# A change to a kernel

A Trainium2 kernel in Tile for eight cores. Each change is traced through the code before it is run; then its result is given, and at the end why.

## The reference

~~~python
import math
import jax, jax.numpy as jnp
from jax import lax
import numpy as np
D_MODEL = 1024
BATCH = 1
SEQ = 1024
DEPTH = 2
N_MIXERS = 2
HEAD_DIM = 64
N_HEADS = D_MODEL // HEAD_DIM
Q_BLOCK = 128
CONV_WIDTH = 31
CONV_INNER = D_MODEL
FFN_DIM = 2816
FFN_CONV_WIDTH = 3
EPS = 1e-6
N_A = (DEPTH + 1) // 2
N_B = DEPTH // 2
kernel_name = "fox_conformer_convffn_hybrid"
def rms_norm(x, g):
    xf = x.astype(jnp.float32)
    y = xf * lax.rsqrt(jnp.mean(xf * xf, axis=-1, keepdims=True) + EPS)
    return (y * g.astype(jnp.float32)).astype(x.dtype)
def causal_dwconv(x, w):
    k, c = w.shape
    return lax.conv_general_dilated(
        x, w[:, None, :].astype(x.dtype), window_strides=(1,), padding=[(k - 1, 0)],
        dimension_numbers=("NWC", "WIO", "NWC"), feature_group_count=c)
def fox_attention(h, w_in, b_f, q_g, k_g, w_o):
    b, s, d = h.shape
    proj = h @ w_in
    q = proj[..., :d].reshape(b, s, N_HEADS, HEAD_DIM)
    k = proj[..., d:2 * d].reshape(b, s, N_HEADS, HEAD_DIM)
    v = proj[..., 2 * d:3 * d].reshape(b, s, N_HEADS, HEAD_DIM)
    f_logit = (proj[..., 3 * d:] + b_f).astype(jnp.float32)
    log_f = jax.nn.log_sigmoid(f_logit)
    cum = jnp.transpose(jnp.cumsum(log_f, axis=1), (0, 2, 1))
    q = rms_norm(q, q_g).astype(jnp.float32)
    k = rms_norm(k, k_g).astype(jnp.float32)
    q = jnp.transpose(q, (0, 2, 1, 3))
    k = jnp.transpose(k, (0, 2, 1, 3))
    v = jnp.transpose(v, (0, 2, 1, 3)).astype(jnp.float32)
    scale = 1.0 / math.sqrt(HEAD_DIM)
    outs = []
    for i in range(s // Q_BLOCK):
        q0, q1 = i * Q_BLOCK, (i + 1) * Q_BLOCK
        qb = q[:, :, q0:q1]
        kb, vb = k[:, :, :q1], v[:, :, :q1]
        logits = jnp.einsum("bhqd,bhkd->bhqk", qb, kb) * scale
        logits = logits + (cum[:, :, q0:q1, None] - cum[:, :, None, :q1])
        qpos = jnp.arange(q0, q1)[:, None]
        kpos = jnp.arange(q1)[None, :]
        logits = jnp.where(kpos <= qpos, logits, -jnp.inf)
        p = jax.nn.softmax(logits, axis=-1)
        outs.append(jnp.einsum("bhqk,bhkd->bhqd", p, vb))
    o = jnp.concatenate(outs, axis=2)
    o = jnp.transpose(o, (0, 2, 1, 3)).reshape(b, s, d).astype(h.dtype)
    return o @ w_o
def conformer_conv(h, w_pw1, b_pw1, w_dw, b_dw, ln_g, w_pw2, b_pw2):
    u = h @ w_pw1 + b_pw1
    a, g = jnp.split(u, 2, axis=-1)
    u = a * jax.nn.sigmoid(g)
    u = causal_dwconv(u, w_dw) + b_dw
    u = rms_norm(u, ln_g)
    u = jax.nn.silu(u)
    return u @ w_pw2 + b_pw2
def conv_ffn(h, w_up, w_dw, b_dw, w_down):
    u = h @ w_up
    u = causal_dwconv(u, w_dw) + b_dw
    gate, val = jnp.split(u, 2, axis=-1)
    return (jax.nn.silu(gate) * val) @ w_down
def setup_float32(seed: int = 0) -> dict:
    key = jax.random.key(0)
    ks = iter(jax.random.split(key, 32))
    D, H, C, F = D_MODEL, N_HEADS, CONV_INNER, FFN_DIM
    out_scale = (2 * DEPTH) ** -0.5
    def nrm(shape, scale):
        return jax.random.normal(next(ks), shape, jnp.float32) * scale
    def gain(shape):
        return 1.0 + nrm(shape, 0.02)
    x = jax.random.normal(next(ks), (BATCH, SEQ, D), jnp.float32)
    fg_base = jnp.linspace(0.0, 4.0, H, dtype=jnp.float32)
    return {
        "x": x,
        "fox_norm_g": gain((N_A, D)),
        "fox_w_in": nrm((N_A, D, 3 * D + H), D ** -0.5),
        "fox_b_f": fg_base[None, :] + nrm((N_A, H), 0.1),
        "fox_q_g": gain((N_A, H, HEAD_DIM)),
        "fox_k_g": gain((N_A, H, HEAD_DIM)),
        "fox_w_o": nrm((N_A, D, D), D ** -0.5 * out_scale),
        "conv_norm_g": gain((N_B, D)),
        "conv_w_pw1": nrm((N_B, D, 2 * C), D ** -0.5),
        "conv_b_pw1": nrm((N_B, 2 * C), 0.02),
        "conv_w_dw": nrm((N_B, CONV_WIDTH, C), CONV_WIDTH ** -0.5),
        "conv_b_dw": nrm((N_B, C), 0.02),
        "conv_ln_g": gain((N_B, C)),
        "conv_w_pw2": nrm((N_B, C, D), C ** -0.5 * out_scale),
        "conv_b_pw2": nrm((N_B, D), 0.02),
        "ffn_norm_g": gain((DEPTH, D)),
        "ffn_w_up": nrm((DEPTH, D, 2 * F), D ** -0.5),
        "ffn_w_dw": nrm((DEPTH, FFN_CONV_WIDTH, 2 * F), FFN_CONV_WIDTH ** -0.5),
        "ffn_b_dw": nrm((DEPTH, 2 * F), 0.02),
        "ffn_w_down": nrm((DEPTH, F, D), F ** -0.5 * out_scale),
    }
def reference_float32(x, fox_norm_g, fox_w_in, fox_b_f, fox_q_g, fox_k_g, fox_w_o,
              conv_norm_g, conv_w_pw1, conv_b_pw1, conv_w_dw, conv_b_dw, conv_ln_g,
              conv_w_pw2, conv_b_pw2,
              ffn_norm_g, ffn_w_up, ffn_w_dw, ffn_b_dw, ffn_w_down):
    for i in range(DEPTH):
        j = i // N_MIXERS
        if i % N_MIXERS == 0:
            h = rms_norm(x, fox_norm_g[j])
            x = x + fox_attention(h, fox_w_in[j], fox_b_f[j], fox_q_g[j], fox_k_g[j], fox_w_o[j])
        else:
            h = rms_norm(x, conv_norm_g[j])
            x = x + conformer_conv(h, conv_w_pw1[j], conv_b_pw1[j], conv_w_dw[j], conv_b_dw[j],
                                   conv_ln_g[j], conv_w_pw2[j], conv_b_pw2[j])
        h = rms_norm(x, ffn_norm_g[i])
        x = x + conv_ffn(h, ffn_w_up[i], ffn_w_dw[i], ffn_b_dw[i], ffn_w_down[i])
    return x
_drawn_inputs = setup_float32
def setup_float32(seed=0):
    import zlib
    import numpy as np
    out = dict(_drawn_inputs(seed))
    spreads = {}
    factors = {'fox_norm_g': 7.938,
     'fox_q_g': 8.0,
     'fox_k_g': 8.0,
     'conv_norm_g': 42.18,
     'conv_b_pw1': 40.837,
     'conv_b_dw': 38.148,
     'conv_ln_g': 62.578,
     'conv_b_pw2': 22.042,
     'ffn_norm_g': 4.776,
     'ffn_b_dw': 5.086}
    for name, (base, spread) in spreads.items():
        noise = np.random.default_rng([zlib.crc32(name.encode()), seed]).standard_normal(out[name].shape)
        drawn = base * np.exp(spread * noise) if base else spread * noise
        out[name] = __import__('jax').numpy.asarray(drawn.astype(out[name].dtype))
    for name, factor in factors.items():
        out[name] = (out[name] * factor).astype(out[name].dtype)
    return out
def setup_inputs():
    return {k: jnp.asarray(v).astype(jnp.bfloat16) for k, v in setup_float32(0).items()}
def reference(**inputs):
    out = reference_float32(**{k: v.astype(jnp.float32) for k, v in inputs.items()})
    return jax.tree.map(lambda v: v.astype(jnp.bfloat16), out)
~~~

## The kernel

This version passes the check below. Parts that the changes do not touch are left out, as marked.

~~~python
from concourse import mybir
import concourse.bass as bass
from concourse.replica_groups import get_cc_xor_peer_info
from concourse.masks import make_identity, make_upper_triangular, make_causal_mask
D = mybir.dt
BF = D.bfloat16
F = D.float32
FR = D.float32r
A = mybir.ActivationFunctionType
O = mybir.AluOpType
X = mybir.AxisListType.X
EPS = 1e-6
ALL = [list(range(8))]
AX = ("core_a", "core_b", "hbm")
CW = (128, 128, 96)
def input_shard_spec():
    return {
        "fox_q_g": (None, AX, None),
        "fox_k_g": (None, AX, None),
        "fox_b_f": (None, AX),
        "conv_w_dw": (None, None, AX),
        "conv_b_dw": (None, AX),
    }
def kernel(tc, ins, outs):
# ... lines 25 to 29 left out
    def act_table(i):
        return act.add_instruction(mybir.InstLoadActFuncSet(
            name=nc.get_next_instruction_name(), act_func_set_id=i, ins=[], outs=[]))
    act_table(6)
    with tc.sbuf_pool(name="per", bufs=1) as per, tc.sbuf_pool(name="wts", bufs=1) as wts:
        idb = per.tile([128, 128], BF, name="idb")
        make_identity(nc, idb[:])
        idf = per.tile([128, 128], F, name="idf")
        make_identity(nc, idf[:])
        idr = per.tile([128, 128], FR, name="idr")
        dve.tensor_copy(idr[:], idf[:])
        onesf = per.tile([128, 128], F, name="onesf")
        dve.memset(onesf[:], 1.0)
        onesr = per.tile([128, 128], FR, name="onesr")
        dve.tensor_copy(onesr[:], onesf[:])
        onesb = per.tile([128, 1], BF, name="onesb")
        dve.memset(onesb[:], 1.0)
        dumb = per.tile([128, 512], BF, name="dumb")
        dve.memset(dumb[:], 0.0)
        def warm(bank, n, rhs=None, cols=512):
            for _ in range(n):
                pe.matmul(bank, lhsT=idb[:] if rhs is not None else dumb[:, 0:128],
                          rhs=dumb[:, 0:cols] if rhs is None else rhs, start=True, stop=True, skip_group_check=True)
        mhalf = per.tile([128, 8], F, name="mhalf")
        dve.memset(mhalf[:], -0.5)
        mask = per.tile([128, 128], BF, name="mask")
        make_causal_mask(nc, mask[:], -1e30)
        trif = per.tile([128, 128], F, name="trif")
        make_upper_triangular(nc, trif[:], 1.0)
        trir = per.tile([128, 128], FR, name="trir")
        dve.tensor_copy(trir[:], trif[:])
        xres = per.tile([128, 8, 128], F, name="xres")
        V1T = per.tile([128, 40], F, name="V1T")
        V2T = per.tile([128, 3], F, name="V2T")
        wq = per.tile([128, 32], F, name="wq")
        epsc = per.tile([128, 1], F, name="epsc")
        dve.memset(epsc[:], EPS)
        F2T = per.tile([128, 4, 3, 4], F, name="F2T")
        hb2 = per.tile([128, 1], F, name="hb2")
        oT = per.tile([128, 8, 128], BF, name="oT")
        with tc.sbuf_pool(name="p1", bufs=1, reuse_waits="tile") as p1, \
                tc.psum_pool(name="ps1", bufs=1, reuse_waits="tile") as ps:
            xb = [p1.tile([128, 1024], BF, name=f"xb{j}") for j in range(8)]
            gr = p1.tile([8, 128], BF, name="gr")
            win = p1.tile([128, 8, 386], BF, name="win")
            row = p1.tile([1, 264], BF, name="row")
            wv = ins["fox_w_in"][0].rearrange("(k p) n -> p k n", p=128)
            xown = p1.tile([128, 1024], BF, name="xown")
# ... lines 78 to 94 left out
            def load_up(l, gate=None):
                t = wts.tile([128, 2, 8, 352], BF, name=f"up{l}", tag="up")
                if gate is not None:
                    dve.tensor_copy(t[0:1, :, 0:8:4, 0], gate[0:1, 0:2, 0:2])
                wu = ins["ffn_w_up"][l].rearrange("(k p) n -> p k n", p=128)
                for g in range(2):
                    for k in range(0, 8, 4):
                        sp.dma_start(out=t[:, g, k:k + 4, :],
                                     in_=wu[:, k:k + 4, bass.ds(pid * 352 + g * 2816, 352)])
                return t
            def wd_tiles(l):
                return [wts.tile([128, n, 1024], BF, name=f"wd{l}{c}", tag=f"wd{c}") for c, n in enumerate((8, 8, 4, 2))]
# ... lines 107 to 121 left out
            def later():
# ... lines 123 to 125 left out
                wo = wts.tile([128, 8, 1024], BF, name="wo")
# ... lines 127 to 130 left out
                V1 = p1.tile([40, 128], BF, name="V1")
# ... lines 132 to 134 left out
                Wr = p1.tile([32, 128], BF, name="Wr")
# ... lines 136 to 142 left out
                V2 = p1.tile([3, 128], BF, name="V2")
# ... lines 144 to 146 left out
                F2 = p1.tile([4, 4, 352], BF, name="F2")
# ... lines 148 to 152 left out
                                     in_=ins["ffn_b_dw"][l:l + 1, bass.ds(pid * 352 + g * 2816, 352)])
                wd0 = wd_tiles(0)
                load_wd(0, wd0, [(c, 0, 8) for c in range(4)])
                pw1 = wts.tile([128, 2, 8, 128], BF, name="pw1")
                pwv = ins["conv_w_pw1"][0].rearrange("(k p) n -> p k n", p=128)
                for g in range(2):
                    sp.dma_start(out=pw1[:, g, :, :], in_=pwv[:, :, bass.ds(pid * 128 + g * 1024, 128)])
                return wo, up0, V1, Wr, V2, F2, wd0, pw1
            gT = p1.tile([128, 8], F, name="gT")
            W = p1.tile([128, 8, 386], FR, name="W")
            gg = p1.tile([128, 130], F, name="gg")
            QT = p1.tile([66, 2, 1024], FR, name="QT")
            KT = p1.tile([66, 2, 1024], FR, name="KT")
            vS = p1.tile([128, 8, 128], BF, name="vS")
            fl = p1.tile([128, 8, 2], F, name="fl")
            hl = p1.tile([128, 8, 2, 2], FR, name="hl")
            qs = [p1.tile([128, 2, 66], F, name=f"qs{j}") for j in range(3)]
            for t in qs:
                dve.memset(t[:, :, 64:66], 1.0)
            ks = p1.tile([128, 8, 2, 66], F, name="ks")
            b1 = p1.tile([128, 8], F, name="b1")
            rsx = p1.tile([128, 8], F, name="rsx")
            xT, tps, pps, pqs, sqs_, rrs, tqs = {}, {}, {}, {}, {}, {}, {}
            def pT(j):
                t = [ps.tile([128, 8, 128], BF, name="tp", tag="sm", bufs=4) for _ in range(2)]
                for k in range(8):
                    pe.transpose(t[k // 4][:, k % 4, :], xb[j][:, k * 128:(k + 1) * 128], idb[:])
                tps[j] = t
                xT[j] = p1.tile([128, 8, 128], FR, name="xT", bufs=3)
            def dT(j):
                dve.tensor_copy(xT[j][:, 0:4, :], tps[j][0][:, 0:4, :])
            def aT(j):
                act.copy(xT[j][:, 4:8, :], tps[j][1][:, 0:4, :])
            def pPP(j):
                pp = ps.tile([128, 1024], F, name="pp", tag="big", bufs=2)
                for k in range(8):
                    pe.matmul(pp[:, 0:386], lhsT=xT[j][:, k, :], rhs=W[:, k, :], start=(k == 0), stop=(k == 7))
                pps[j] = pp
            def aPQ(j):
                pqs[j] = p1.tile([128, 386], F, name="pq", bufs=3)
                act.copy(pqs[j][:], pps[j][:, 0:386])
            def gSQ(j):
                sqs_[j] = p1.tile([128, 4, 64], F, name="sq", bufs=2)
                pq = pqs[j]
                pool.tensor_tensor(sqs_[j][:].rearrange("p a b -> p (a b)"), pq[:, 0:256], pq[:, 0:256], O.mult)
            def dSS(j):
                rrs[j] = p1.tile([128, 4], F, name="rr", bufs=3)
                dve.reduce_sum(rrs[j][:], sqs_[j][:], axis=X)
            def aRR(j):
                act.activation(rrs[j][:], rrs[j][:], A.Ln, scale=1.0 / 64, bias=b1[:, j:j + 1])
                act.activation(rrs[j][:], rrs[j][:], A.Exp, scale=-0.5)
            def dQS(j):
                pq, rr, q_ = pqs[j], rrs[j], qs[j % 3]
                for h in range(2):
                    dve.scalar_tensor_tensor(q_[:, h, 0:64], pq[:, h * 64:h * 64 + 64], rr[:, h:h + 1],
                                             gg[:, h * 64:h * 64 + 64], O.mult, O.mult)
            def dFL(j):
                dve.scalar_tensor_tensor(fl[:, j, :], pqs[j][:, 384:386], rsx[:, j:j + 1], gg[:, 128:130], O.mult, O.add)
            def gKS(j):
                for h in range(2):
                    pool.tensor_scalar(ks[:, j, h, 0:64], pqs[j][:, 128 + h * 64:192 + h * 64],
                                       rrs[j][:, 2 + h:3 + h], None, O.mult)
            def aVS(j):
                act.activation(vS[:, j, :], pqs[j][:, 256:384], A.Copy, scale=rsx[:, j:j + 1])
            def pTQ(j):
                t = ps.tile([128, 512], F, name="tq", tag="sm", bufs=4)
                for h in range(2):
                    pe.transpose(t[0:66, h * 128:h * 128 + 128], qs[j % 3][:, h, :], idf[:])
                tqs[j] = t
            def aQT(j):
                act.copy(QT[:, :, j * 128:(j + 1) * 128], tqs[j][0:66, 0:256].rearrange("p (h t) -> p h t", h=2))
            ch = {}
            def cD1(g):
                f_ = fl[:, g * 4:g * 4 + 4, :]
                nm = p1.tile([128, 4, 2], F, name="nm", bufs=2)
                na = p1.tile([128, 4, 2], F, name="na", bufs=2)
                dve.tensor_scalar(nm[:], f_, 0.0, None, O.min)
                dve.scalar_tensor_tensor(na[:], nm[:], 2.0, f_, O.mult, O.subtract)
                ch[g] = (nm, na)
            def cA2(g):
                nm, na = ch[g]
                act.activation(na[:], na[:], A.Exp)
                act.activation(na[:], na[:], A.Ln, bias=1.0)
            def cD3(g):
                nm, na = ch[g]
                L = p1.tile([128, 4, 2], F, name="L", bufs=2)
                dve.tensor_tensor(L[:], na[:], nm[:], O.subtract)
                g4 = slice(4 * g, 4 * g + 4)
                dve.tensor_copy(hl[:, g4, 0, :], L[:])
                dve.tensor_tensor(hl[:, g4, 1, :], L[:], hl[:, g4, 0, :].bitcast(F), O.subtract)
            def cPm(g, pc, prev, first):
                for jp in prev:
                    a0 = max(0, jp + 1 - 4 * g)
                    pe.matmul(pc[:, 4 * a0:16].rearrange("p (a b) -> p a b", b=4), lhsT=onesr[:],
                              rhs=hl[:, jp].rearrange("p b c -> p (b c)").unsqueeze(1).to_broadcast([128, 4 - a0, 4]),
                              start=(first and jp == prev[0]), stop=(jp == 4 * g + 2), skip_group_check=True)
            def cP0(g):
                pcs[g] = ps.tile([128, 512], F, name="pc", tag="sm", bufs=4)
                if g:
                    cPm(g, pcs[g], list(range(4 * g)), True)
            pcs = {}
            def cP4(g):
                g4 = slice(4 * g, 4 * g + 4)
                if g not in pcs:
                    cP0(g)
                pc = pcs[g]
                pe.matmul(pc[:, 0:16], lhsT=trir[:], rhs=hl[:, g4].rearrange("p a b c -> p (a b c)"),
                          start=(g == 0), stop=False, skip_group_check=True)
                cPm(g, pc, list(range(4 * g, 4 * g + 3)), False)
                ch[g] = pc
            def cD5(g):
                pc = ch[g]
                g4 = slice(4 * g, 4 * g + 4)
                cu = p1.tile([128, 4, 2], F, name="cu", bufs=2)
                dve.reduce_sum(cu[:], pc[:, 0:16].rearrange("p (j s h) -> p j h s", s=2, h=2), axis=X)
                cb = p1.tile([128, 4, 2], BF, name="cb", bufs=2)
                dve.tensor_copy(cb[:], cu[:])
                dve.tensor_copy(ks[:, g4, :, 64], cb[:])
                dve.tensor_tensor(ks[:, g4, :, 65], cu[:], cb[:], O.subtract)
            tks = {}
            def pTK(j):
                t = ps.tile([128, 512], F, name="tk", tag="sm", bufs=4)
                for h in range(2):
                    pe.transpose(t[0:66, h * 128:h * 128 + 128], ks[:, j, h, :], idf[:])
                tks[j] = t
            def aKT(j):
                act.copy(KT[:, :, j * 128:(j + 1) * 128], tks[j][0:66, 0:256].rearrange("p (h t) -> p h t", h=2))
            st = {}
            le = [None]
            Ss = {}
            def pS(i, h):
                n = (i + 1) * 128
                S = ps.tile([128, 1024], F, name="S", tag="big", bufs=2)
                for c0 in range(0, n, 512):
                    c1 = min(n, c0 + 512)
                    pe.matmul(S[:, c0:c1], lhsT=QT[:, h, i * 128:(i + 1) * 128], rhs=KT[:, h, c0:c1],
                              start=True, stop=c1 < n, skip_group_check=True)
                pe.matmul(S[:, n - 128:n], lhsT=idb[:], rhs=mask[:], start=False, stop=True, skip_group_check=True)
                Ss[i, h] = S
            def dM(i, h):
                n = (i + 1) * 128
                m = p1.tile([128, 3], F, name="m", bufs=6)
                dve.reduce_max(m[:, 0:1], Ss[i, h][:, 0:n], axis=X, negate=True)
                st[i, h] = [m, None, None, None]
            def aE(i, h):
                n = (i + 1) * 128
                P = p1.tile([128, 1024], BF, name="P", bufs=4)
                m = st[i, h][0]
                le[0] = act.activation(P[:, 0:n], Ss.pop((i, h))[:, 0:n], A.Exp, bias=m[:, 0:1], scale=1.0,
                                       accum_out=m[:, 1:2])
                st[i, h][1] = P
            def pPT(i, h):
                t = ps.tile([128, 8, 128], BF, name="pt", tag="sm", bufs=4)
                for k in range(i + 1):
                    pe.transpose(t[:, k, :], st[i, h][1][:, k * 128:(k + 1) * 128], idb[:])
                st[i, h][2] = t
            def cPT(i, h):
                t = st[i, h][2]
                PT = p1.tile([128, 8, 128], BF, name="PT", bufs=3)
                (act.copy if (h == 0 and i >= 5) else dve.tensor_copy)(PT[:, 0:i + 1, :], t[:, 0:i + 1, :])
                m = st[i, h][0]
                dve.reciprocal(m[:, 2:3], m[:, 1:2])
                st[i, h][3] = PT
            pvs = {}
            def pV(i, h):
                PT = st[i, h][3]
                t = ps.tile([128, 512], F, name="pv", tag="sm", bufs=4)
                if 0 < i < 4:
                    warm(t[:, 64:512], 1, cols=448)
                for k in range(i + 1):
                    pe.matmul(t[:, 0:64], lhsT=PT[:, k, :], rhs=vS[:, k, h * 64:h * 64 + 64],
                              start=(k == 0), stop=(k == i))
                pvs[i, h] = t
            ob = {}
            def aOb(i, h):
                if h == 0:
                    ob[i] = p1.tile([128, 128], BF, name="ob", bufs=3)
                o, v, r = ob[i][:, h * 64:h * 64 + 64], pvs.pop((i, h))[:, 0:64], st[i, h][0][:, 2:3]
                if i:
                    act.activation(o, v, A.Copy, scale=r)
                else:
                    dve.tensor_scalar(o, v, r, None, O.mult)
            def aO(i):
                t2 = ps.tile([128, 8, 128], BF, name="ot", tag="sm", bufs=4)
                pe.transpose(t2[:, 0, :], ob[i][:], idb[:])
                dve.tensor_copy(oT[:, i, :], t2[:, 0, :])
            units = [(i, h) for i in (1, 2, 3, 4, 5, 6, 7, 0) for h in range(2)]
            U = len(units)
            def step(n):
                if n < U:
                    pS(*units[n])
                    dM(*units[n])
                if 4 <= n < U + 4:
                    aOb(*units[n - 4])
                if 2 <= n < U + 2:
                    pPT(*units[n - 2])
                    cPT(*units[n - 2])
                if n < U:
                    aE(*units[n])
                if 3 <= n < U + 3:
                    pV(*units[n - 3])
                if n >= 6 and n % 2 == 0:
                    aO(units[n - 6][0])
            def vecs():
                t = ps.tile([128, 8, 128], BF, name="tv", tag="sm", bufs=4)
                pe.transpose(t[:, 0, 0:40], V1[:], idb[0:40, 0:40])
                pe.transpose(t[:, 1, 0:3], V2[:], idb[0:3, 0:3])
                pe.transpose(t[:, 1, 4:36], Wr[:], idb[0:32, 0:32])
                for lg in range(4):
                    for c in range(3):
                        o_ = (lg * 3 + c) * 4
                        pe.transpose(t[0:CW[c], 2, o_:o_ + 4], F2[:, lg, c * 128:c * 128 + CW[c]], idb[0:4, 0:4])
                act.copy(V1T[:], t[:, 0, 0:40])
                act.copy(V2T[:], t[:, 1, 0:3])
                act.copy(wq[:], t[:, 1, 4:36])
                for c in range(3):
                    dve.tensor_copy(F2T[0:CW[c], :, c, :],
                                    t[0:CW[c], 2, 0:48].rearrange("p (a c b) -> p a c b", a=4, c=3)[:, :, c, :])
                act.activation(hb2[:], V2T[:, 2:3], A.Copy, scale=0.5)
                t = ps.tile([128, 8, 128], BF, name="tx", tag="sm", bufs=4)
                for k in range(8):
                    pe.transpose(t[:, k, :], xown[:, k * 128:(k + 1) * 128], idb[:])
                act.copy(xres[:], t[:])
            def ggs():
                rowf = p1.tile([1, 132], F, name="rowf")
                dve.scalar_tensor_tensor(rowf[:, 0:128], row[:, 0:128], 0.125, row[:, 128:256], O.mult, O.mult)
                dve.tensor_copy(rowf[:, 128:130], row[:, 256:258])
                pg = ps.tile([128, 512], F, name="pg", tag="sm", bufs=4)
                pe.matmul(pg[:, 0:130], lhsT=onesf[0:1, :], rhs=rowf[:, 0:130], start=True, stop=True)
                dve.tensor_copy(gg[:], pg[:, 0:130])
            E = mybir.EngineType
            jk = p1.tile([128, 1024], BF, name="jk")
            sso = p1.tile([128, 1], F, name="sso")
            ssA = p1.tile([128, 8, 1], F, name="ssA")
            ssv = ssA[:].rearrange("p a b -> p (a b)")
            def wsc(k):
                if k >= 4 and k % 2:
                    act.activation(W[:, k, :], win[:, k, :], A.Copy, scale=gT[:, k:k + 1])
                else:
                    dve.tensor_scalar(W[:, k, :], win[:, k, :], gT[:, k:k + 1], None, O.mult)
            with tc.manual_schedule(engines={E.PE, E.Activation, E.DVE, E.Pool, E.SP}):
                dm = ps.tile([128, 1024], F, name="dm", tag="big", bufs=2)
                warm(dm[:, 0:512], 9)
                tp = ps.tile([128, 8, 128], BF, name="tp", tag="sm", bufs=4)
                pe.transpose(tp[:, 0, 0:8], gr[:], idb[0:8, 0:8])
# ... lines 398 to 400 left out
                aT(0)
                warm(dm[:, 0:512], 10)
                for k in range(4):
                    wsc(k)
                for k in range(4, 8):
                    wsc(k)
                act.activation(jk[:], xown[:], A.Square, accum_out=sso[:])
                with tc.collective(replica_groups=ALL, shared_outs=[ssA[:]], sems=1) as cc:
                    inc = cc.remote_dma_broadcast_einops(ssA[:], sso[:], remote_sem=cc.sems[0], repeat="R p f -> S p R f")
                    wo, up0, V1, Wr, V2, F2, wd0, pw1 = later()
                    cc.wait_inc(cc.sems[0], inc, acquire=[ssA[:]])
                pPP(0)
                pT(1)
                dT(1)
                aT(1)
                aPQ(0)
                gSQ(0)
                pT(2)
                ggs()
                for j in range(1, 7):
                    pPP(j)
                    if j < 6:
                        pT(j + 2)
                    if j >= 3:
                        aQT(j - 3)
                    dT(j + 1)
                    aT(j + 1)
                    if j == 5:
                        cD3(0)
                    if j == 6:
                        cD5(0)
                    aPQ(j)
                    gSQ(j)
                    dSS(j - 1)
                    if j == 1:
                        dve.tensor_scalar(b1[:], ssv, EPS / 1024, EPS * EPS, O.mult, O.add)
                        act.activation(rsx[:], ssv, A.Ln, scale=1.0 / 1024, bias=epsc[:])
                        act.activation(rsx[:], rsx[:], A.Exp, scale=-0.5)
                    aRR(j - 1)
                    dQS(j - 1)
                    aVS(j - 1)
                    gKS(j - 1)
                    for jj in range(0 if j == 1 else j, j + 1):
                        dFL(jj)
                    if j == 3:
                        cD1(0)
                    if j == 4:
                        cA2(0)
                    if j >= 2:
                        pTQ(j - 2)
                    if j == 5:
                        cP4(0)
                    if j == 6:
                        for k in range(3):
                            pTK(k)
                pPP(7)
                for k in range(3):
                    aKT(k)
                dSS(6)
                aRR(6)
                aPQ(7)
                gSQ(7)
                step(0)
                dQS(6)
                dFL(7)
                cD1(1)
                aVS(6)
                gKS(6)
                pTQ(5)
                cA2(1)
                step(1)
                cD3(1)
                aQT(4)
                pTK(3)
                aKT(3)
                dSS(7)
                aRR(7)
                step(2)
                cP4(1)
                dQS(7)
                cD5(1)
                aVS(7)
                gKS(7)
                aQT(5)
                pTQ(6)
                aQT(6)
                step(3)
                pTK(4)
                aKT(4)
                pTQ(7)
                aQT(7)
                step(4)
                pTK(5)
                aKT(5)
                step(5)
                pTK(6)
                aKT(6)
                step(6)
                pTK(7)
                aKT(7)
                step(7)
                for n in range(8, U + 4):
                    step(n)
                    if n >= U + 1:
                        warm(ps.tile([128, 1024], F, name="S", tag="big", bufs=2)[:, 0:512], 2)
                    if n == 9:
                        vecs()
                aO(units[-1][0])
        tl = act_table(18)
        tc.add_manual_dep(tl.ins, le[0].ins.name,
                          mybir.DependencyInfo(mybir.DependencyClass.NoSync, mybir.DependencyReason.DATA), reason="table")
        with tc.sbuf_pool(name="p2", bufs=1, reuse_waits="tile") as p2, \
                tc.psum_pool(name="ps2", bufs=1, reuse_waits="tile") as ps:
            def peer(arm, r, x):
                return get_cc_xor_peer_info(arm.logical - arm.logical % 8 + r, x, node_id_4=arm.node_id_4)
            def bank(nm):
                return ps.tile([128, 512], F, name=nm, tag="b", bufs=8)
            pw2 = wts.tile([128, 8, 1024], BF, name="pw2", tag="wo")
            pw2v = ins["conv_w_pw2"][0].rearrange("(r p) d -> p r d", p=128)
            def a2a(src, dst):
                with tc.collective(replica_groups=ALL, shared_outs=[dst], sems=1) as cc:
                    inc = cc.remote_dma_broadcast_einops(dst, src, remote_sem=cc.sems[0],
                                                         rearrange="R p S f -> S p R f")
                    cc.wait_inc(cc.sems[0], inc, acquire=[dst])
            def rstd_diag(ss):
                v = p2.tile([128, 2], F, name="rv", bufs=2)
                dve.tensor_scalar(v[:, 0:1], ss, 1.0 / 1024, EPS, O.mult, O.add)
                pool.tensor_tensor(v[:, 1:2], v[:, 0:1], mhalf[:, 0:1], O.pow)
                dg = p2.tile([128, 128], FR, name="rdg", bufs=2)
                dve.tensor_scalar(dg[:], idf[:], v[:, 1:2], None, O.mult)
                return dg
            def rstd_mm(dg):
                pr = bank("pr")
                pe.matmul(pr[:, 0:128], lhsT=onesr[:], rhs=dg[:], start=True, stop=True)
                return pr
            def times_g(res, gcol, eng):
                t = p2.tile([128, 8, 128], F, name="resg", bufs=1)
                for m in range(8):
                    g = V1T[:, gcol + m:gcol + m + 1]
                    if eng is act:
                        act.activation(t[:, m, :], res[:, m, :], A.Copy, scale=g)
                    else:
                        eng.tensor_scalar(t[:, m, :], res[:, m, :], g, None, O.mult)
                return t
            class ResidAG:
                def __init__(self, produce, res, resg, gcol):
                    self.hx = [p2.tile([128, 8, 2, 128], BF, name=f"hx{c}", bufs=1) for c in range(4)]
                    self.R = p2.tile([128, 8, 128], F, name="Rg", bufs=1)
                    self.x = xn = p2.tile([128, 8, 128], F, name="xn", bufs=2)
                    self.ctx = tc.collective(replica_groups=ALL,
                                             shared_outs=[h[:] for h in self.hx] + [self.R[:]], sems=5)
                    cc = self.cc = self.ctx.__enter__()
                    pss = bank("pss")
                    sqs = []
                    def pmm(c):
                        for m in range(2):
                            pe.matmul(pss[:, 0:1], lhsT=sqs[c][:, m, :], rhs=onesb[:], start=(c == 0 and m == 0),
                                      stop=(c == 3 and m == 1))
                    for c in range(4):
                        b = produce(c)
                        n_ = xn[:, 2 * c:2 * c + 2, :]
                        xg = p2.tile([128, 2, 128], BF, name="xg", bufs=4)
                        for m in range(2):
                            mm = 2 * c + m
                            dve.scalar_tensor_tensor(xg[:, m, :], b[:, m * 128:(m + 1) * 128],
                                                     V1T[:, gcol + mm:gcol + mm + 1], resg[:, mm, :], O.mult, O.add)
                        dve.tensor_tensor(n_, b[:, 0:256].rearrange("p (m t) -> p m t", m=2),
                                          res[:, 2 * c:2 * c + 2, :], O.add)
                        self.inc = cc.remote_dma_broadcast_einops(
                            self.hx[c][:].rearrange("p r m t -> p r (m t)"), xg[:].rearrange("p m t -> p (m t)"),
                            remote_sem=cc.sems[c], repeat="R p f -> S p R f")
                        sq = p2.tile([128, 2, 128], BF, name="sqx", bufs=4)
                        act.activation(sq[:], n_, A.Square)
                        sqs.append(sq)
                        if c >= 2:
                            pmm(c - 2)
                    pmm(2)
                    warm(bank("wm")[:, 0:256], 6, cols=256)
                    pmm(3)
                    self.dg = rstd_diag(pss[:, 0:1])
                    self.wait(0)
                    self.wait(1)
                def wait(self, c):
                    self.cc.wait_inc(self.cc.sems[c], self.inc, acquire=[self.hx[c][:] if c < 4 else self.R[:]])
                def finish(self, after=None):
                    pr = rstd_mm(self.dg)
                    rs = p2.tile([128, 128], F, name="rsn", bufs=2)
                    dve.tensor_copy(rs[:], pr[:, 0:128])
                    self.cc.remote_dma_broadcast_einops(self.R[:], rs[:], remote_sem=self.cc.sems[4],
                                                        repeat="R p f -> S p R f")
                    for c in (2, 3, 4):
                        self.wait(c)
                    self.ctx.__exit__(None, None, None)
                    return after(self.R) if after else None
            def proj_T(w, a):
                def produce(c):
                    b = bank("po")
                    for m in range(2):
                        mm = 2 * c + m
                        for r in range(8):
                            pe.matmul(b[:, m * 128:(m + 1) * 128], lhsT=w[:, r, mm * 128:(mm + 1) * 128],
                                      rhs=a[:, r, :], start=(r == 0 and m == 0), stop=(r == 7),
                                      skip_group_check=True)
                    return b
                return produce
            def proj_H(w, a):
                bs = [bank("po") for _ in range(4)]
                def mm(m, r, start):
                    pe.matmul(bs[m // 2][:, (m % 2) * 128:(m % 2 + 1) * 128], lhsT=w[:, r, m * 128:(m + 1) * 128],
                              rhs=a[:, r, :], start=start, stop=(r == 7), skip_group_check=True)
                for r in range(4):
                    for m in range(6):
                        mm(m, r, r == 0 and m % 2 == 0)
                def produce(c):
                    for r in range(4 if c < 3 else 0, 8):
                        for m in (2 * c, 2 * c + 1):
                            mm(m, r, r == 0 and m % 2 == 0)
                    return bs[c]
                return produce
            def ffn_up(l, up, ag, after):
                hx, Rg = ag.hx, ag.R
                def mms(c, bk, order):
                    for kc, t, g, m in order:
                        k = 2 * kc + m
                        pe.matmul(bk[t][g][:], lhsT=up[:, g, k, c * 128:c * 128 + 128],
                                  rhs=hx[kc][:, 4 * t:4 * t + 4, m, :], start=(k == 0), stop=(k == 7))
                def mmt(b, c0, w_, gs):
                    for k in range(8):
                        for n, (g, t) in enumerate([(g, t) for g in gs for t in range(2)]):
                            pe.matmul(b[n * w_:n * w_ + w_, :], lhsT=up[:, g, k, c0:c0 + w_],
                                      rhs=hx[k // 2][:, 4 * t:4 * t + 4, k % 2, :], start=(k == 0), stop=(k == 7),
                                      skip_group_check=True, tile_position=(0, n * w_))
                order = [(kc, t, g, m) for kc in range(4) for t in range(2) for g in range(2) for m in range(2)]
                o0 = sorted(order, key=lambda v: (v[1] * 2 + v[2] == 3, v[0], v[1], v[2], v[3]))
                o1 = sorted(order, key=lambda v: (v[1], v[2], v[0], v[3]))
                bk0 = [[bank("pu") for _ in range(2)] for _ in range(2)]
                mms(0, bk0, o0[:6])
                ld = ag.finish(after)
                mms(0, bk0, o0[6:])
                aA = [p2.tile([128, n, 128], BF, name=f"aA{c}", bufs=1) for c, n in enumerate((8, 8, 4, 2))]
                us, acs, prev = {}, {}, []
                RA = p2.tile([128, 4, 128], F, name="RA", bufs=1)
                RB = p2.tile([128, 4, 128], F, name="RB", bufs=1)
                v4_ = "p (r t) -> p r t"
                def taps(u, o, fw, cv, k, p=128):
                    dve.scalar_tensor_tensor(cv[:], u[:, o - 2 + k:o + 510 + k], fw[:, k:k + 1], cv[:], O.mult, O.add)
                def ident(u, o, fw, cv):
                    act.activation(cv[:], u[:, o:o + 512], A.Identity, bias=fw[:, 3:4], scale=fw[:, 2:3])
                def gate(out_, sg, v, eng):
                    eng.tensor_tensor(out_, sg, v, O.mult)
                def unit(c, t, bk):
                    o = 2 + t * 512
                    u = us[c]
                    fw = [F2T[:, 2 * l + g, c, :] if c < 2 else FA[:, 2 * l + g, :] for g in range(2)]
                    cv = [p2.tile([128, 512], F, name=f"cv{g}", bufs=2) for g in range(2)]
                    sg = p2.tile([128, 512], F, name="sg", bufs=2)
                    R_ = Rg[:, 4 * t:4 * t + 4, :] if c < 2 else RA[:]
                    def scale(g):
                        if t == 0:
                            dve.memset(u[g][:, 0:2], 0.0)
                        dve.tensor_tensor(u[g][:, o:o + 512].rearrange(v4_, r=4), bk[g][:].rearrange(v4_, r=4), R_, O.mult)
                        if c == 2:
                            dve.tensor_copy(u[g][64:128, 0:2], u[g][0:64, 512:514])
                        ident(u[g], o, fw[g], cv[g])
                    if c < 2:
                        scale(0)
                        if prev:
                            prev[0]()
                        scale(1)
                        s1 = p2.tile([128, 512], F, name="s1", bufs=2)
                        act.activation(s1[:], u[1][:, o - 1:o + 511], A.Copy, scale=fw[1][:, 1:2])
                        taps(u[0], o, fw[0], cv[0], 1)
                        if prev and (c, t) != (1, 1):
                            prev[1]()
                        pool.tensor_tensor(cv[1][:], cv[1][:], s1[:], O.add)
                        if prev and (c, t) == (1, 1):
                            prev[1]()
                    else:
                        acs[3] = p2.tile([128, 4, 128], BF, name="acB", bufs=1)
# ... lines 680 to 682 left out
                    def p0():
                        taps(u[0], o, fw[0], cv[0], 0)
                        act.activation(sg[:], cv[0][:], A.Silu)
                    def p1():
                        taps(u[1], o, fw[1], cv[1], 0)
                        gate(acs[c][:, 4 * t:4 * t + 4, :].rearrange("p r t -> p (r t)"), sg[:], cv[1][:], pool)
# ... lines 689 to 694 left out
                def unit_b(b, scale_a):
                    u = p2.tile([128, 1026], F, name="u0", bufs=2)
                    cv = p2.tile([128, 512], F, name="cv0", bufs=2)
                    sg = p2.tile([128, 512], F, name="sg", bufs=2)
# ... lines 699 to 711 left out
                with tc.collective(replica_groups=ALL, shared_outs=[a[:] for a in aA], sems=3) as cc:
                    def send(c):
                        return cc.remote_dma_broadcast_einops(aA[c][:], acs[c][:], remote_sem=cc.sems[c],
                                                              rearrange="R p S f -> S p R f")
                    for c in range(3):
# ... lines 717 to 726 left out
                        us[c] = [p2.tile([128, 1026], F, name=f"u{g}", bufs=2) for g in range(2)]
                        acs[c] = p2.tile([128, 8, 128], BF, name="ac", bufs=2)
# ... lines 729 to 761 left out
                def mm(c, r, m):
                    pe.matmul(bs[m // 2][:, (m % 2) * 128:(m % 2 + 1) * 128], lhsT=wd[c][:, r, m * 128:(m + 1) * 128],
                              rhs=aA[c][:, r, :], start=(c == 0 and r == 0 and m % 2 == 0), stop=(c == 3 and r == 1),
                              skip_group_check=True)
# ... lines 766 to 772 left out
                def produce(c4):
                    for c, n in ((0, 8), (1, 8), (2, 4), (3, 2)):
                        if c == 0 or (c4 < 3 and c < 2):
                            continue
                        for r in range(n):
                            for m in (2 * c4, 2 * c4 + 1):
                                mm(c, r, m)
                    return bs[c4]
                return produce
            with tc.manual_schedule(engines={E.PE, E.Pool, E.DVE, E.Activation}):
                wm = bank("wm")
                warm(wm[:], 6, rhs=oT[:, 4:8, :].rearrange("p a b -> p (a b)"))
                oA = p2.tile([128, 8, 128], BF, name="oA")
                a2a(oT[:], oA[:])
                ist = p2.tile([128, 32], F, name="ist")
                dve.tensor_tensor(ist[:], idf[:, 0:32], idf[:, 32:64], O.add)
                dve.tensor_tensor(ist[:], ist[:], idf[:, 64:96], O.add)
                dve.tensor_tensor(ist[:], ist[:], idf[:, 96:128], O.add)
                dve.tensor_scalar(ist[:], ist[:], 0.5, None, O.mult)
                wst = p2.tile([128, 32, 32], BF, name="wst")
                dve.tensor_tensor(wst[:], ist[:].unsqueeze(1).to_broadcast([128, 32, 32]),
                                  wq[:].unsqueeze(2).to_broadcast([128, 32, 32]), O.mult)
                FA = p2.tile([128, 4, 4], F, name="FA")
                FB = p2.tile([128, 2, 4], F, name="FB")
# ... lines 797 to 800 left out
                cU = p2.tile([128, 4, 1056], BF, name="cU")
                dve.memset(cU[:, :, 0:32], 0.0)
                ag = ResidAG(proj_T(wo, oA), xres, times_g(xres, 0, act), 0)
                def load_pw2(R):
                    dve.tensor_copy(pw2[0:1, 0:8:2, 0], R[0:1, 0:4, 0])
                    for r in range(0, 8, 2):
                        sp.dma_start(out=pw2[:, r:r + 2, :], in_=pw2v[:, r:r + 2, :])
# ... lines 808 to 811 left out
                xb2 = p2.tile([128, 8, 128], F, name="xb2")
            cO = p2.tile([128, 8, 128], BF, name="cO")
            v4 = "p (r t) -> p r t"
            with tc.manual_schedule(engines={E.PE, E.Pool, E.DVE, E.Activation}):
                bk = [[bank("pw") for _ in range(2)] for _ in range(2)]
                def pwm(t, g, kc):
                    for m in range(2):
                        k = 2 * kc + m
                        pe.matmul(bk[t][g][:], lhsT=pw1[:, g, k, :], rhs=hx[kc][:, 4 * t:4 * t + 4, m, :],
                                  start=(k == 0), stop=(k == 7))
                a_ = [p2.tile([128, 512], F, name="cv0", bufs=2) for _ in range(2)]
                g_ = [p2.tile([128, 512], F, name="cv1", bufs=2) for _ in range(2)]
                cu = [p2.tile([128, 512], BF, name="cu", bufs=2) for _ in range(2)]
                def scale_r(dst, b, t):
                    dve.tensor_tensor(dst[:].rearrange(v4, r=4), b[:].rearrange(v4, r=4), Rg[:, 4 * t:4 * t + 4, :], O.mult)
                def sig(t):
                    act.activation(g_[t][:], g_[t][:], A.Tanh, bias=hb2[:], scale=0.5)
                    if t:
                        act.activation(a_[t][:], a_[t][:], A.Identity, bias=V2T[:, 1:2])
                def shifts(t, part=range(16)):
                    for n in part:
                        q, sh = n // 4, n % 4
                        o = 31 - sh + t * 512
                        e = (dve.tensor_copy, act.copy, dve.tensor_copy, dve.tensor_copy,
                             pool.tensor_copy)[n % 5]
                        e(cU[32 * sh:32 * sh + 32, q, o:o + 512], cu[t][32 * q:32 * q + 32, :])
                def glu(t):
                    dve.scalar_tensor_tensor(cu[t][:], g_[t][:], 1.0, a_[t][:], O.add, O.mult)
                def conv(t):
                    b = bank("pc")
                    for a in range(8):
                        for q in range(4):
                            pe.matmul(b[32 * q:32 * q + 32, :], lhsT=wst[:, q * 8 + a, :],
                                      rhs=cU[:, q, t * 512 + 4 * a:t * 512 + 4 * a + 512],
                                      start=(a == 0), stop=(a == 7), skip_group_check=True, tile_position=(0, 32 * q))
                    return b
                def conv_out(t, b):
                    act.activation(cO[:, 4 * t:4 * t + 4, :].rearrange("p r t -> p (r t)"), b[:], A.Identity,
                                   bias=V2T[:, 0:1])
                for kc in range(4):
                    pwm(0, 1, kc)
                    pwm(0, 0, kc)
                    if kc == 0:
                        wd1 = wd_tiles(1)
                        def load_next(R):
                            t = load_up(1, R)
                            load_wd(1, wd1, [(0, 0, 4)], R)
                            return t
                        ag.finish()
                        for m in range(8):
                            pool.tensor_scalar(xb2[:, m, :], x2[:, m, :], V1T[:, 32 + m:33 + m], None, O.add)
                for g in (1, 0):
                    for kc in range(4):
# ... lines 865 to 867 left out
                sig(0)
                dve.tensor_scalar(a_[0][:], a_[0][:], V2T[:, 1:2], None, O.add)
                up1 = load_next(Rg)
                glu(0)
# ... lines 872 to 875 left out
                sig(1)
                warm(bank("wm")[:, 0:256], 4, cols=256)
                b0 = conv(0)
                glu(1)
                shifts(1)
                conv_out(0, b0)
                warm(bank("wm")[:, 0:256], 6, cols=256)
                conv_out(1, conv(1))
                cA = p2.tile([128, 8, 128], BF, name="oA")
                warm(bank("wm")[:], 5)
                a2a(cO[:], cA[:])
                load_wd(1, wd1, [(0, 4, 8)], cA)
# ... lines 888 to 890 left out
                gd = p2.tile([128, 128], F, name="gd")
                gs = p2.tile([128, 1], F, name="gs")
                dve.scalar_tensor_tensor(gd[:], pG[:, 0:128], 1.0, idf[:], O.mult, O.mult, accum_out=gs[:])
                warm(bank("wm")[:], 5)
                resg = times_g(xb2, 16, act)
                pr = rstd_mm(rstd_diag(gs[:]))
                warm(bank("wm")[:], 3)
                z = p2.tile([128, 8, 128], BF, name="z")
                for r2 in range(4):
                    zf = p2.tile([128, 2, 128], F, name="zf", bufs=3)
# ... lines 901 to 904 left out
            with tc.manual_schedule(engines={E.PE, E.Pool, E.DVE, E.Activation}):
                ag = ResidAG(proj_H(pw2, z), xb2, resg, 16)
                x3 = ag.x
                x3r = p2.tile([128, 8, 128], FR, name="x3r")
                act.copy(x3r[:], x3[:])
                finb = wts.tile([128, 4, 8, 256], BF, name="fin", tag="wo")
                fin = [finb[:, c, :, :] for c in range(4)]
                def load_last(R):
                    for f in fin[0:2]:
                        dve.memset(f, 0.0)
                    for f in fin[2:4]:
                        act.copy(f.rearrange("p (a r) t -> p a (r t)", a=4),
                                 dumb[:].unsqueeze(1).to_broadcast([128, 4, 512]))
                    load_wd(1, wd1, [(1, 0, 8), (2, 0, 8), (3, 0, 8)], R)
                aA, _ = ffn_up(1, up1, ag, load_last)
                bs = [bank("pf") for _ in range(4)]
                def fmm(s, c):
                    for c_, r in [(c, r) for r in range(8)] if c < 2 else [(2, r) for r in range(4)] + [(3, r) for r in range(2)]:
                        pe.matmul(bs[s][:, 0:256], lhsT=aA[c_][:, r, :], rhs=wd1[c_][:, r, s * 256:(s + 1) * 256],
                                  start=False, stop=(c_ == 3 and r == 1), skip_group_check=True)
                fos = [p2.tile([128, 256], BF, name="fo", bufs=4) for _ in range(4)]
# ... lines 926 to 952 left out
~~~

## The check

Each version is built for the chip and then run in the instruction-level simulator with its race detector on. The run must end, and the outputs must be finite and agree with the reference within bounds. A version can fail by a data race, a semaphore race, a deadlock, NaN or inf, wrong values, a read of memory that it has not written, or a refusal by the build. The simulator fills memory that was never written with NaN and refuses most reads of bytes that still belong to an earlier tile. Tile gives a tile its slot at its first write; tiles of one tag take their slots in the order in which the code first writes them, while other ready work may be reordered; a deadlock over slots is found when the kernel is built.

## Change 1, to the kernel above

~~~diff
--- before.py
+++ after.py
@@ -256,6 +256,8 @@
                 if g not in pcs:
                     cP0(g)
                 pc = pcs[g]
+                if g:
+                    warm(pc[:, 64:512], 4, cols=448)
                 pe.matmul(pc[:, 0:16], lhsT=trir[:], rhs=hl[:, g4].rearrange("p a b c -> p (a b c)"),
                           start=(g == 0), stop=False, skip_group_check=True)
                 cPm(g, pc, list(range(4 * g, 4 * g + 3)), False)
@@ -503,9 +505,8 @@
                     step(n)
                     if n >= U + 1:
                         warm(ps.tile([128, 1024], F, name="S", tag="big", bufs=2)[:, 0:512], 2)
-                    if n == 9:
-                        vecs()
                 aO(units[-1][0])
+                vecs()
         tl = act_table(18)
         tc.add_manual_dep(tl.ins, le[0].ins.name,
                           mybir.DependencyInfo(mybir.DependencyClass.NoSync, mybir.DependencyReason.DATA), reason="table")
@@ -560,12 +561,17 @@
                         b = produce(c)
                         n_ = xn[:, 2 * c:2 * c + 2, :]
                         xg = p2.tile([128, 2, 128], BF, name="xg", bufs=4)
+                        def add():
+                            dve.tensor_tensor(n_, b[:, 0:256].rearrange("p (m t) -> p m t", m=2),
+                                              res[:, 2 * c:2 * c + 2, :], O.add)
+                        if c == 3:
+                            add()
                         for m in range(2):
                             mm = 2 * c + m
                             dve.scalar_tensor_tensor(xg[:, m, :], b[:, m * 128:(m + 1) * 128],
                                                      V1T[:, gcol + mm:gcol + mm + 1], resg[:, mm, :], O.mult, O.add)
-                        dve.tensor_tensor(n_, b[:, 0:256].rearrange("p (m t) -> p m t", m=2),
-                                          res[:, 2 * c:2 * c + 2, :], O.add)
+                        if c < 3:
+                            add()
                         self.inc = cc.remote_dma_broadcast_einops(
                             self.hx[c][:].rearrange("p r m t -> p r (m t)"), xg[:].rearrange("p m t -> p (m t)"),
                             remote_sem=cc.sems[c], repeat="R p f -> S p R f")
~~~

### Trace

**Step 1. The diff, hunk by hunk.**
- Hunk 1, `cP4(g)`: for `g` nonzero, four `warm` matmuls into `pc[:, 64:512]`, the "pc" tile (tag "sm", one PSUM bank), placed between `cP0(g)` and the `trir` matmul.
- Hunk 2: `vecs()` moves from loop trip n == 9 to after the last `aO`. It touches tags "sm" (tv, tx), `V1T`, `V2T`, `wq`, `F2T`, `hb2` and `xres`.
- Hunk 3, `ResidAG`: the residual add becomes a closure `add()`. For c == 3 it runs before the two `xg` writes, for c < 3 after them. It touches `n_`, `b`, `res`.

**Step 2. Hunk 1, operands.** `warm(pc[:, 64:512], 4, cols=448)` has `rhs=None`, so lhsT is `dumb[:, 0:128]` and rhs is `dumb[:, 0:448]`. Both are BF16 in SBUF and zeroed by `dve.memset(dumb[:], 0.0)`. The output is 128 partitions by 448 fp32, inside the 512-column bank of `pc`. The operands are legal and written. The flags are `start=True, stop=True, skip_group_check=True`, so a group check will not object.

**Step 3. Hunk 1, first trip, g = 0.** `if g:` is false. `cP0(0)` allocates the tile and issues nothing. The `trir` matmul has `start=(g == 0)`, so True, and `cPm` adds jp = 0, 1, 2. Nothing changes for this group.

**Step 4. Hunk 1, g = 1, the PE order.** `cP4(1)` is called once, after `step(2)`. `pcs` has no key 1, so `cP0(1)` runs: `pcs[g] = ps.tile([128, 512], F, ...)`, then `cPm(g, pcs[g], list(range(4 * g)), True)`, with prev = [0, 1, 2, 3].
- jp = 0: a0 = max(0, 1 - 4) = 0, columns 0:16, `start=(first and jp == prev[0])` is True. The bank's bits clear, columns 0:16 are written and their bits set.
- jp = 1, 2, 3: a0 = 0, columns 0:16, start False. They accumulate. Columns 0:16 now hold, in each of the four 4-column blocks, the column total of `hl` for blocks 0 to 3, which is tokens 0 to 511.

Then the four new matmuls run with start=True on columns 64:512. Then comes the `trir` matmul on `pc[:, 0:16]` with `start=(g == 0)`, that is False.

**Step 5. Question: does a start on columns 64:512 affect columns 0:16?** The Trainium skill's PSUM page says that a matmul with the first-of-group flag clears the written bits of the whole 2 KiB bank holding its output, over the quadrants it writes, whichever bytes it covers, and leaves the data alone. The output here has 128 partitions, so all four quadrants are cleared. Columns 0:16 keep their numbers but lose their bits. The PE completes matmuls in program order, and PE is in the `manual_schedule` list, so this sequence is the one executed.

The `trir` matmul, with start False, meets clear bits in columns 0:16. It overwrites and sets the bits. The total of tokens 0 to 511 is gone. Next `cPm(1, pc, [4, 5, 6], False)` runs: jp = 4 has a0 = 1 and adds to columns 4:16, jp = 5 to 8:16, jp = 6 to 12:16. These land on set bits and accumulate properly. The final contents are the cumulative sum of group 1 alone, starting from zero at token 512.

**Step 6. Does another place add the missing offset?** `cD5(1)` does `dve.reduce_sum(cu[:], pc[:, 0:16]...)`, then writes `ks[:, g4, :, 64]` and `ks[:, g4, :, 65]` straight from `cu`. Nothing carries group 0 into it. `pTK(4)` to `pTK(7)` transpose these into `KT`, and `pS` multiplies them by the 1.0 columns of `qs`. No later term restores the sum.

**Step 7. Does the loss cancel in softmax?** The query-side cumulative term is constant over a row, so omitting it is harmless. The lost offset applies only to keys 512 to 1023, while keys 0 to 511 keep theirs. Rows 0 to 511 see no group 1 keys and are unaffected. Rows 512 to 1023 see both, so the relative weight is wrong.

Size: `fox_norm_g` carries a factor of 7.938 and the weights have scale D^-0.5, so forget logits have spread near 8 around a bias of 0 to 4. The mean of -log f is then of order 1 to 3 per token, and over 512 tokens the lost offset is many hundreds to over a thousand. The content term has spread near 64 (gains of 8 on q and k, 64 dimensions, scale 1/8). Keys from 512 on are pushed far below those near 511, so late rows attend to the wrong keys. The values there have spread near 8, so the attention output, added to `x` of spread 1, is badly wrong on half the sequence.

**Step 8. Could this become NaN or inf first?** `dM` takes the row maximum over everything written, and `aE` exponentiates at most 0, so the sum is at least about 1 and the reciprocal is finite. The overwritten columns are all written by `trir`, and `cD5` reads only 0:16. The result is finite.

**Step 9. Hunk 2, who reads the moved outputs.** `V1T`, `xres` and `wq` are first read in the second phase: `times_g(xres, 0, act)` and the `wst` build. `vecs()` precedes those in the code. Its sources `V1`, `V2`, `Wr`, `F2` and `xown` are p1 tiles, and p1 is still open. The tiles "tv" and "tx" are first written after the last "ot", in code order on tag "sm", and the earlier "sm" users all have their readers issued before. `vecs` uses only copies on ScalarE; the skill lists copy among the functions in every table set, so the load of set 18 does not upset them. This hunk closes.

**Step 10. Hunk 3, closure and order.** `add` is called in the same trip that defines it, so `b`, `n_` and `c` hold that trip's values. For c = 3, `n_` is columns 6:8 of `xn`; each DVE op reads PSUM `b` as its only PSUM tensor and writes SBUF. `xg` does not read `n_`, and the `A.Square` activation follows both. `xn` still gets its slot at c = 0. The swap commutes.

**Step 11. Weighing.** Hunks 2 and 3 hold. Hunk 1 is certain on every schedule: the start flag of the filler matmuls clears the bits of an open accumulation in the same bank, and the next accumulating matmul drops the carry of tokens 0 to 511. The skill says that such a mistake gives wrong numbers and no error, so the forecast is a run that ends with finite outputs that miss the reference in rows from 512 on, and beyond through the later layers.

Verdict before the run: it gives wrong values (chance of passing: 3 in 100).

### Result

The version gave wrong values.

~~~text
AssertionError: relative error 8.370047e-01 > 2e-2
assert 0.8370047134020123 < 0.02
~~~

## Trying a fix

Step 5 found this fault: the four `warm` matmuls in `cP4(1)` drop the carry, which gives the relative error of 0.837 against the bound of 0.02. The filler has to run before the carry's own starting matmul, so it belongs in `cP0`, ahead of `cPm`.

~~~diff
--- before.py
+++ after.py
@@ -250,4 +250,5 @@
                 pcs[g] = ps.tile([128, 512], F, name="pc", tag="sm", bufs=4)
                 if g:
+                    warm(pcs[g][:, 64:512], 4, cols=448)
                     cPm(g, pcs[g], list(range(4 * g)), True)
             pcs = {}
@@ -257,6 +258,4 @@
                     cP0(g)
                 pc = pcs[g]
-                if g:
-                    warm(pc[:, 64:512], 4, cols=448)
                 pe.matmul(pc[:, 0:16], lhsT=trir[:], rhs=hl[:, g4].rearrange("p a b c -> p (a b c)"),
                           start=(g == 0), stop=False, skip_group_check=True)
~~~

The filler now closes before `cPm` opens the sum with its own start at jp = 0. No start follows until `cD5` has read the sum, so the `trir` matmul adds to the carry. `pV` already uses this order of filler, then start. Tile counts and the four matmuls stay the same. What remains is a fault that the wrong values hid in the moved `vecs()` or in `add()`; both read and write in a valid order, so passing is likely. Chance of passing: 95 in 100.

The patched version passed the check.

The run confirms that the filler's place was the fault: with the four matmuls ahead of `cPm`, the jp = 0 start opens the sum after them and the values agree. The patched version was not run on a chip. The patch cures the fault and gives up nothing of the change, since the fillers stay inside `cP4(1)` through `cP0(1)`. The moves of `vecs()` and `add()` passed with it, but no run tested either alone. The printed lines show no other filler in the bank of an open sum.

## Why change 1 failed

By the Trainium skill's PSUM page, a start flag clears the written bits of the whole 2 KiB bank on every quadrant written, not the data, and a matmul without start overwrites where the bit is clear. Before the change the jp = 0 matmul of `cPm` was the only start in this bank for `g` = 1, so `trir` met set bits. By the same page a chip would also give wrong numbers with no error; not run.

The trace in hindsight. The forecast was right. Steps 4 and 5 decided it and hold.

Step 7 is too broad: "Keys from 512 on are pushed far below those near 511". `cD3` makes L the positive -log f, so keys near 1023 still hold the sum over 512 to 1023, of the same order as the sum over 0 to 511. The far drop holds for keys shortly after 512. The weights are wrong either way.

Step 9's first-reader claim partly rests on left-out lines. The patched version keeps the `vecs()` move and the `add()` order and passes, so the check found no fault in the two together.

To carry over. When a filler matmul with `start=True` is inserted into a PSUM bank, check whether an accumulation in that bank and quadrants is already open: even on disjoint columns it clears that group's written bits, and the next matmul without start overwrites the partial sum.
